# A change to a kernel

A Trainium2 kernel in Tile. Each change is traced through the code before it is run; then its result is given, and at the end why.

## The inputs

From the reference program:

~~~python
D_MODEL = 1024
BATCH = 1
SEQ = 256
DEPTH = 2
MEM_LEN = 256
HEAD_DIM = 64
MIX_WIDTH = 2 * D_MODEL
SSD_WIDTH = MIX_WIDTH // 2
RWKV_WIDTH = MIX_WIDTH - SSD_WIDTH
SSD_HEADS = SSD_WIDTH // HEAD_DIM
SSD_GROUPS = 2
SSD_STATE = 128
SSD_CONV = 4
SSD_CHUNK = 128
SSD_XBC = SSD_WIDTH + 2 * SSD_GROUPS * SSD_STATE
SSD_IN = SSD_WIDTH + SSD_XBC + SSD_HEADS
RWKV_HEADS = RWKV_WIDTH // HEAD_DIM
RWKV_DECAY_LORA = 64
RWKV_ICLR_LORA = 64
RWKV_GATE_LORA = 128
RWKV_IN = 3 * RWKV_WIDTH + RWKV_DECAY_LORA + RWKV_ICLR_LORA + RWKV_GATE_LORA
EVEN_IN = SSD_IN + RWKV_IN
MOBA_HEADS = D_MODEL // HEAD_DIM
MOBA_BLOCK = 256
MOBA_TOPK = 3
MOBA_QBLOCK = 128
XATTN_HEADS = 4
XATTN_HEAD_DIM = D_MODEL // XATTN_HEADS
FFN_RAW = -(-8 * D_MODEL // 3)
FFN_HIDDEN = -(-FFN_RAW // 256) * 256
N_EVEN = (DEPTH + 1) // 2
N_ODD = DEPTH // 2
DEEPNORM_ALPHA = (2 * DEPTH) ** 0.25
DEEPNORM_BETA = (8 * DEPTH) ** -0.25
LN_EPS = 1e-5
RMS_EPS = 1e-5
RWKV_LNX_EPS = 64e-5
GRID_W = 64
def setup_inputs(seed=0):
    out = dict(first_inputs(seed))
    for name, value in second_inputs(seed + 1).items():
        if name != "x":
            out[name + "_2"] = value
    return out
def setup_inputs(seed=0):
    import zlib
    import numpy as np
    out = dict(_drawn_inputs(seed))
    spreads = {}
    factors = {'ada_b_2': 3.432,
     'norm_mix_2': 6.793,
     'norm_ffn_2': 6.605,
     'conv_b1_2': 8.0,
     'conv_dw_b_2': 8.0,
     'conv_norm_2': 8.0}
    for name, (base, spread) in spreads.items():
        noise = np.random.default_rng([zlib.crc32(name.encode()), seed]).standard_normal(out[name].shape)
        drawn = base * np.exp(spread * noise) if base else spread * noise
        out[name] = jnp.asarray(drawn.astype(out[name].dtype))
    for name, factor in factors.items():
        out[name] = (out[name] * factor).astype(out[name].dtype)
    return out
~~~

## The kernel

This version passes the check below. Parts that the changes do not touch are left out, as marked.

~~~python
import math
from contextlib import ExitStack, contextmanager
import numpy as np
import concourse.bass as bass
import concourse.tile as tile
from concourse import mybir
F32 = mybir.dt.float32
F32R = mybir.dt.float32r
AF = mybir.ActivationFunctionType
OP = mybir.AluOpType
AX = mybir.AxisListType
PSUM = bass.MemoryType.PSUM
ALPHA = math.sqrt(2.0)
RC = math.exp(-0.5)
NPE = ((8,8,8,8,8,10,14,22), (4, 4, 5, 7, 9, 11, 12, 13))
ADA0 = (0, 2, 4, 6)
GAP0 = (4, 4, 4)
# ... lines 18 to 27 stand in the diff
def fm_units(w, order=None):
    k, n = w.shape
    u = w.reshape(k // 128, 128, n // 128, 128).transpose(2, 1, 0, 3)
# ... lines 31 to 33 left out
def tm_units(w):
    k, n = w.shape
    u = w.reshape(k // 256, 2, 128, n // 512, 512).transpose(3, 0, 2, 1, 4)
    return np.ascontiguousarray(u).reshape(n // 512, k // 256, 128, 1024)
# ... lines 38 to 61 left out
CONST = {}
# ... lines 63 to 115 left out
def layout(inp):
    I = {k: np.asarray(v) for k, v in inp.items()}
# ... lines 118 to 122 left out
    we = I["even_w_in"][0]
    rw = 2576
    wl, al, gl = we[:, rw + 3072 : rw + 3136], we[:, rw + 3136 : rw + 3200], we[:, rw + 3200 : rw + 3328]
    out["w_lora"] = fm_units(np.concatenate([wl, al, gl], 1))
    order = [s * 8 + p for p in range(8) for s in range(3)]
# ... lines 128 to 134 stand in the diff
    out["g2"] = np.ascontiguousarray(I["rwkv_g2"][0])
    w = I["odd_w_qkv"][0]
    out["w_oqk"] = fm_units(np.ascontiguousarray(w[:, :2048]), [s * 8 + p for p in range(8) for s in range(2)])
    out["w_ov"] = tm_units(np.ascontiguousarray(w[:, 2048:]))
    out["w_oo"] = tm_units(I["odd_w_out"][0])
    for L in range(2):
# ... lines 141 to 178 left out
    for g, names in (("c1", _C1), ("c2", _C2), ("c3", _C3), ("c4", _C4)):
        out[g] = np.concatenate([arr[n] for n in names], 1)
# ... lines 181 to 194 stand in the diff
        nc.scalar.activation(hi, raw, AF.Copy)
        lo = pool.tile([128, 1024], F32R, tag="lo", bufs=n, name="wlo")
        if self.pool_every and self.count % self.pool_every == 0:
            nc.gpsimd.tensor_tensor(lo, raw, hi, OP.subtract)
# ... lines 199 to 210 stand in the diff
        l = p.tile([128, 8, 256], F32R, tag=tag + "l", bufs=bufs, name=name + "l")
        return h, l
    def t(self, shape, tag, bufs=1, dtype=F32):
        return self.tmp.tile(shape, dtype, tag=self.tag + tag, bufs=bufs, name=self.tag + tag)
class Kern:
    def __init__(self, tc, A, tap=None, stop=None):
        self.tc, self.nc, self.A = tc, tc.nc, A
        self.tap = tap or (lambda *a: None)
        self.stop = stop
        self.after = self.last = self.pending = None
        self.kv = {}
# ... lines 222 to 224 left out
        with tc.high_priority(offset=tc.cur_priority - base):
# ... lines 226 to 229 left out
    def col(self, name, i=0, n=1):
        off = COLS[name][0] + i
        return self.cols[:, off : off + n]
# ... lines 233 to 235 left out
    def split(self, src, hi, lo, pool=False):
# ... lines 237 to 244 left out
    def mm(self, ps, a, b, start, stop):
        i = self.nc.tensor.matmul(ps, a, b, start=start, stop=stop)
        if self.after is not None:
            self.tc.add_manual_dep(i.ins, self.after, ORDER, reason="filler")
            self.after = None
        else:
            self.last = i.ins.name
    def mm_fm(self, ps, w, xh, xl, nk=8):
        wh, wl = w
# ... lines 254 to 258 left out
    def mm_tm(self, pss, w, ah, al, kt, first, last):
        wh, wl = w
        for t in range(2):
            s = slice(t * 128, (t + 1) * 128)
            for kk in range(2):
                k = kt + kk
                bh, bl = wh[:, kk * 512 : (kk + 1) * 512], wl[:, kk * 512 : (kk + 1) * 512]
                self.mm(pss[t], ah[:, k, s], bh, first and kk == 0, False)
                self.mm(pss[t], ah[:, k, s], bl, False, False)
                self.mm(pss[t], al[:, k, s], bh, False, last and kk == 1)
    def load_after(self, out, ap, env, n):
        i = self.nc.sync.dma_start(out, ap)
        self.tc.add_manual_dep(i.ins, env.loads[n], ORDER, reason="order")
    def fill_gap(self, work, n):
        last = self.last
        with self.prio(1000000):
            for _ in range(n):
                self.after = last
                if next(work, None) is None:
                    break
        self.after, self.last = None, last
    def weave(self, work, n, left=None):
        if left:
            n = min(n, left[0])
# ... lines 283 to 295 stand in the diff
        for i in range(2):
            for t in range(2):
                nc.tensor.transpose(ps[:, i, t * 128 : (t + 1) * 128], x[:, t, (2 * q + i) * 128 : (2 * q + i + 1) * 128], self.ident)
        self.split(ps, ah[:, 2 * q : 2 * q + 2, :], al[:, 2 * q : 2 * q + 2, :])
    def ln_add(self, env, nh, pss, alpha, first=True, last=True):
        nc, x = self.nc, self.x
        for t in range(2):
            xs = x[:, t, nh * 512 : (nh + 1) * 512]
            nc.vector.scalar_tensor_tensor(xs, xs, alpha if first else 1.0, pss[t], OP.mult, OP.add)
            if last:
                nc.vector.bn_stats(self.st[:, t, nh, :], xs)
    def ln_finish(self, env, idx, eps, transpose=True):
# ... lines 308 to 311 left out
        for t in range(2):
# ... lines 313 to 316 left out
            rs = env.t([128, 1], "rs", 2)
            self.rsqrt(rs, ve, 1)
            st.append((mv[:, 0:1], rs))
        for h in range(2):
            s = slice(h * 512, (h + 1) * 512)
            for t in range(2):
                mu, rs = st[t]
# ... lines 324 to 339 left out
        g = self.lnpool.tile([128, 1024], F32, tag="lng", name="lng")
        b = self.lnpool.tile([128, 1024], F32, tag="lnb", name="lnb")
# ... lines 342 to 345 left out
    def ffn_up(self, env, wu, p, xh, xl, hh, hl):
# ... lines 347 to 350 left out
        th = env.t([128, 2, 256], "tt", env.ntt)
        nc.scalar.activation(th, pg, AF.Tanh, scale=0.5)
# ... lines 353 to 358 left out
        self.split(h, hh, hl, pool=True)
    def ffn(self, env, wu, wd, xh, xl, add, between=lambda p: None):
        pss = [[env.tp_tile([128, 512], "dn") for _ in range(2)] for _ in range(2)]
        def up(p):
            h = env.hid.tile([128, 2, 2, 256], F32R, tag="hid", bufs=2, name="hid")
            self.ffn_up(env, wu, p, xh, xl, h[:, 0], h[:, 1])
            return h
        h = up(0)
        for p in range(11):
            hn = up(p + 1) if p < 10 else None
            between(p)
            for nh in range(2):
                self.mm_tm(pss[nh], env.load(wd[nh, p]), h[:, 0], h[:, 1], 0, p == 0, p == 10)
            h = hn
        for nh in range(2):
            add(nh, pss[nh])
    def ffn_parts(self, env, wu, wd, xh, xl, add):
        for p0 in range(0, 11, 2):
            n = min(2, 11 - p0)
            hid = env.hid.tile([128, 2, 4, 256], F32R, tag="hid", name="hid")
# ... lines 379 to 389 stand in the diff
            nc.sync.dma_start(wdt, A["w_dt"])
            wdh, wdl = T([128, 8, 16], "wdh", dtype=F32R), T([128, 8, 16], "wdl", dtype=F32R)
# ... lines 392 to 426 left out
            for g in range(2):
                bc = []
                xs = T([128, 2, 512], "xs")
                for i in range(6):
# ... lines 431 to 433 left out
                    self.mm_fm(pp, env.load(A["w_xbc"][6 * g + i]), xh, xl)
                    ti = (8 + g, 10 + g)[i] if i < 2 else 4 * g + i - 2
                    u = T([128, 256], "cu%d" % i if i < 2 else "cu", 1 if i < 2 else 2)
                    nc.scalar.activation(u, pp, AF.Identity, scale=self.col("cw", ti * 4 + 3), bias=self.col("cb", ti))
# ... lines 438 to 444 stand in the diff
                        bc.append(u)
                    else:
                        pt = env.tp_tile([128, 2, 128], "pxt")
                        for c in range(2):
                            nc.tensor.transpose(pt[:, c, :], u[:, c * 128 : (c + 1) * 128], self.ident)
# ... lines 450 to 457 left out
                for c in range(2):
                    s = slice(c * 128, (c + 1) * 128)
                    nc.tensor.matmul(pc[:, c, :], B2[:, s], C2[:, s], start=True, stop=True)
                nc.vector.tensor_tensor(cbm, pc, trq[:, None, :].to_broadcast([128, 2, 128]), OP.mult)
                pt = env.tp_tile([128, 128], "pbt")
# ... lines 463 to 469 stand in the diff
                prev = T([128, 512], "prev")
                nc.scalar.activation(prev, pst, AF.Copy, scale=0.25)
                for c in range(2):
                    py = env.acc_tile([128, 8, 64], "py")
                    for q in range(2):
# ... lines 475 to 479 left out
                        for j in range(4):
                            h = 8 * g + 4 * q + j
                            nc.scalar.activation(rl[:, j, :], pg[:, j, :], AF.Relu, scale=-1.0, bias=ac[:, c, h : h + 1])
                        nc.scalar.activation(rl, rl, AF.Exp, scale=-1.0)
                        nc.vector.tensor_tensor(rl, rl, cbm[:, c, :][:, None, :].to_broadcast([128, 4, 128]), OP.mult)
# ... lines 485 to 527 stand in the diff
        nc = self.nc
        e, s, s2, p = [pool.tile(shape, F32, tag="sp%d" % i, name="sp%d" % i) for i in range(4)]
# ... lines 530 to 541 left out
    def rwkv(self, env, xh, xl, pq):
        nc, A = self.nc, self.A
        with ExitStack() as es:
            rp = es.enter_context(self.tc.tile_pool(name="rwkv", bufs=1))
            def T(shape, tag, bufs=1, dtype=F32):
                return rp.tile(shape, dtype, tag=tag, bufs=bufs, name=tag)
# ... lines 548 to 551 left out
            omu, hw0, ha0, hka, oka, _ = [cv[:, a:b] for a, b in ((0, 26), (26, 34), (34, 42), (42, 50), (50, 58), (58, 66))]
            nc.vector.tensor_scalar(omu, self.col("mu", 0, 26), -1.0, 1.0, op0=OP.mult, op1=OP.add)
            nc.vector.tensor_scalar(hw0, self.col("w0", 0, 8), 0.5, None, op0=OP.mult)
# ... lines 555 to 581 left out
            G = [dict() for _ in range(8)]
            def front(p):
                g, tp = G[p], env.tp_tile
                fs = slice(p * 128, (p + 1) * 128)
# ... lines 586 to 619 left out
                rs = T([128, 4], "rs")
# ... lines 621 to 627 left out
                nc.vector.scalar_tensor_tensor(kn, k, self.col("kk", p), pr, OP.mult, OP.mult)
# ... lines 629 to 662 left out
            def inverse(*ps):
                n, u4 = len(ps), 4 * len(ps)
                def tq(shape, name):
                    return pq.tile(shape, F32, tag="T", bufs=tbufs, name=name)
                am = T([128, u4, 64], "ex", n)
                b32, b64 = bmat
                for half, hs in ((1, slice(0, 64)), (0, slice(64, 128))):
                    mm = lambda m: self.cst(m)[hs, :][:, None, :].to_broadcast([64, 4, 64])
# ... lines 671 to 686 left out
                for half, hs in ((1, slice(0, 64)), (0, slice(64, 128))):
                    mm = lambda m: self.cst(m)[hs, :][:, None, :].to_broadcast([64, 4, 64])
# ... lines 689 to 730 left out
                g["py"] = py = pq.tile([128, 2, 2, 64], F32, tag="y", name="py")
# ... lines 732 to 764 left out
            def post(p):
                g, tp = G[p], env.tp_tile
# ... lines 767 to 774 left out
                yt = T([128, 256], "yt")
# ... lines 776 to 804 left out
    def mem_kv(self, env, pool, L):
# ... lines 806 to 812 stand in the diff
        vm = pool.tile([128, 2, 1024], F32, tag="vm", name="vm")
        self.kv[L] = km, vm
        for j in range(4):
            ps = env.acc_tile([128, 2, 256], "pk")
            for i in range(2):
                self.mm_fm(ps[:, i, :], env.load(A["w_xk%d" % L][2 * j + i]), mh, ml)
                if i:
                    nc.scalar.activation(km[:, 2 * j : 2 * j + 2, :], ps, AF.Copy)
                yield True
        for nh in range(2):
            pss = [env.acc_tile([128, 512], "dn") for _ in range(2)]
            for j in range(4):
                self.mm_tm(pss, env.load(A["w_xv%d" % L][nh, j]), mh, ml, 2 * j, j == 0, j == 3)
                if j == 3:
# ... lines 827 to 833 stand in the diff
        with ExitStack() as es:
            ap = es.enter_context(self.tc.tile_pool(name="xat%d" % L, bufs=1))
            def T(shape, tag, bufs=1, dtype=F32):
                return ap.tile(shape, dtype, tag=tag, bufs=bufs, name=tag)
# ... lines 838 to 845 left out
                ps = env.tp_tile([128, 2, 256], "ps")
# ... lines 847 to 865 left out
            for h in range(4):
                q, qn = qn, proj(h + 2) if h < 2 else None
# ... lines 868 to 873 stand in the diff
        s = s.rearrange("p a b -> p (a b)") if len(s.shape) == 3 else s
        n = len(parts)
        mx = T([128, n], "mx", bufs)
# ... lines 877 to 881 left out
        for sl, j in parts:
            nc.scalar.activation(P[:, sl], s[:, sl], AF.Exp, bias=mx[:, j : j + 1], scale=scale, accum_out=sm[:, j : j + 1])
        rc = T([128, n], "rc", bufs)
        nc.vector.reciprocal(rc, sm)
        if not norm:
            return P, rc
# ... lines 888 to 894 stand in the diff
            ap = es.enter_context(self.tc.tile_pool(name="moba", bufs=1))
            def T(shape, tag, bufs=1, dtype=F32):
                return ap.tile(shape, dtype, tag=tag, bufs=bufs, name=tag)
# ... lines 898 to 915 left out
                    ps = env.tp_tile([128, 384], "ps")
# ... lines 917 to 938 left out
            for p in range(8):
                qk, qkn = qkn, proj(p + 2) if p < 6 else None
# ... lines 941 to 955 stand in the diff
                for kk in range(2):
                    k, s = 2 * kp + kk, slice(kk * 512, kk * 512 + 512)
# ... lines 958 to 964 stand in the diff
                    nc.tensor.matmul(pt[:, i, :], self.adr[:, i * 128 : (i + 1) * 128], self.sum2[0:36], start=True, stop=True)
                o = 4 * n
                nc.vector.tensor_tensor(m[:, o : o + 4, :], pt, self.col("adab", L * 48 + o, 4)[:, :, None].to_broadcast([128, 4, 2]), OP.add)
                if n % 6 == 3:
# ... lines 969 to 974 stand in the diff
        th = pool.tile([128, 1024], F32, tag="junk", name="junk")
        for c in range(n):
            nc.sync.dma_start(self.crow[:, c, :], self.A["crow"][c : c + 1, :].to_broadcast([128, 1024]))
            nc.scalar.activation(th, self.crow[:, c, :], AF.Tanh, scale=0.5)
            nc.vector.scalar_tensor_tensor(self.crow[:, c, :], th, 1.0, self.crow[:, c, :], OP.add, OP.mult)
        return th
    def ada_sums(self, env, L, mods, conds):
        nc, A = self.nc, self.A
        m, gm = mods
# ... lines 984 to 990 stand in the diff
                if n == 8 * j + 7:
                    p = m[:, 8 * j : 8 * j + 8, 0:nc_]
                    nc.vector.tensor_tensor(p, p, self.col("adab", L * 48 + 8 * j, 8)[:, :, None].to_broadcast([128, 8, nc_]), OP.add)
# ... lines 994 to 997 left out
    def ada_flush(self):
        if self.pending:
            self.pending()
        self.pending = None
    def gate(self, env, mods, tile0, j, pool, tag):
        nc = self.nc
        g = pool.tile([128, 1024], F32, tag=tag, name=tag)
        for h in range(2):
            ps = env.tp_tile([128, 512], "pgt")
            for i in range(4):
                c = mods[:, tile0 + 4 * h + i, j : j + 1]
                nc.tensor.matmul(ps[:, i * 128 : (i + 1) * 128], c.to_broadcast([128, 128]), self.ident, start=True, stop=True)
            nc.scalar.activation(g[:, h * 512 : (h + 1) * 512], ps, AF.Copy, scale=0.5)
        return g
    def modulate(self, env, x, gm, sh, j):
        nc = self.nc
        ah, al = env.act_pair("mod")
        rs = []
# ... lines 1016 to 1025 left out
        def turn(q):
            ps = env.tp_tile([128, 2, 256], "xt")
            for i in range(2):
                n = 2 * q + i
# ... lines 1030 to 1036 stand in the diff
        for t in range(2):
            nc.tensor.matmul(pb[:, t * 128 : (t + 1) * 128], rs[t].to_broadcast([128, 128]), self.ident, start=True, stop=True)
# ... lines 1039 to 1052 left out
    def gated_add(self, env, x, g, nh, pss):
        nc = self.nc
        s = slice(nh * 512, (nh + 1) * 512)
        for t in range(2):
            tm = env.t([128, 512], "tt", env.ntt)
            nc.vector.tensor_tensor(tm, pss[t], g[:, s], OP.mult)
            (nc.gpsimd if t and nh == 0 else nc.vector).tensor_tensor(x[:, t, s], x[:, t, s], tm, OP.add)
    def finish(self, env, g, nh, pss):
        self.gated_add(env, self.x, g, nh, pss)
# ... lines 1062 to 1068 stand in the diff
        def proj(i):
            ps = env.acc_tile([128, 2, 256], "pc1")
            for j in range(2):
                self.mm_fm(ps[:, j, :], env.load(A["w_c1"][2 * i + j]), xh, xl)
            th = env.t([128, 2, 256], "tt", env.ntt)[:, 0, :]
# ... lines 1074 to 1084 left out
        def taps_pe(i, u):
            pt = env.tp_tile([128, 256], "pcv")
            n = npe[i]
            ds = [diag(i, j) for j in range(min(n, ndg))]
            for j in range(n):
# ... lines 1090 to 1110 stand in the diff
            pt = env.tp_tile([128, 2, 128], "pcy")
            for t in range(2):
                nc.tensor.transpose(pt[:, t, :], y[:, t * 128 : (t + 1) * 128], self.ident)
            nc.scalar.activation(yt[:, :, i * 128 : (i + 1) * 128], pt, AF.Copy)
        u, un = proj(0), proj(1)
        y = taps_pe(0, u)
        for i in range(8):
# ... lines 1118 to 1125 stand in the diff
            st = T([128, 2, 6], "cst", 2)
            for h in range(2):
                nc.vector.bn_stats(st[:, h, :], yt[:, t, h * 512 : (h + 1) * 512])
# ... lines 1129 to 1132 left out
            rs = T([128, 1], "crs", 2)
            self.rsqrt(rs, ve, 1)
            nc.vector.tensor_scalar(yt[:, t, :], yt[:, t, :], mv[:, 0:1], rs, op0=OP.subtract, op1=OP.mult)
        ah, al = env.act_pair("cv")
        for j in range(4):
# ... lines 1138 to 1141 left out
            th = env.t([128, 2, 256], "tt", env.ntt)
            for i in range(2):
                n = 2 * j + i
                nc.scalar.activation(th[:, i, :], ps[:, i, :], AF.Tanh, scale=self.hcn[:, n : n + 1])
            nc.vector.tensor_scalar(th, th, 1.0, None, op0=OP.add)
            for i in range(2):
                n = 2 * j + i
# ... lines 1149 to 1155 stand in the diff
        nd = pool.tile([128, 8], F32, tag="nd", name="nd")
        nc.vector.tensor_scalar(nd[:, 0:4], self.row("df"), -1.0, None, op0=OP.mult)
# ... lines 1158 to 1161 left out
    def decay_head(self, T, lg, h):
        nc = self.nc
        D = T([128, 4, 256], "D")
        def table(n):
            t = T([128, 512], "tab", 2)
            _, off, w = CONST[n]
# ... lines 1168 to 1183 left out
        nc, A = self.nc, self.A
# ... lines 1185 to 1194 left out
        for nh in range(4):
# ... lines 1196 to 1202 left out
    def retention(self, env, pool, xh, xl, lg, g):
        nc, A = self.nc, self.A
        def T(shape, tag, bufs=1, dtype=F32):
            return pool.tile(shape, dtype, tag=tag, bufs=bufs, name=tag)
# ... lines 1207 to 1212 left out
        for h in range(4):
# ... lines 1214 to 1248 left out
            for t in range(2):
# ... lines 1250 to 1258 left out
                rs = T([128, 1], "rr", 2)
# ... lines 1260 to 1269 left out
        for nh in range(2):
# ... lines 1271 to 1275 left out
    def run(self):
        tc, nc, A = self.tc, self.nc, self.A
        with ExitStack() as top:
            def pool(st, name, side="left", **kw):
                return st.enter_context(tc.tile_pool(name=name, bufs=1, side=side, **kw))
            self.keep = keep = pool(top, "keep")
            self.small = pool(top, "small")
            act = pool(top, "act")
            wp = pool(top, "w")
# ... lines 1285 to 1296 stand in the diff
            for _ in range(WARM):
# ... lines 1298 to 1304 stand in the diff
            nc.sync.dma_start(c1, A["c1"])
            self.ct = {"c1": c1}
            self.ident = self.cst("ident")
# ... lines 1308 to 1325 left out
            hp = keep.tile([128, 24], F32, name="hp")
            self.hcn, self.hb1 = hp[:, 0:8], hp[:, 8:24]
# ... lines 1328 to 1405 stand in the diff
                        h = self.modulate(fill, xc, g1[:, 0], sh(m1, 0), 1)
                    work = self.ret_ctx(fill, kcp, *h)
                    self.fill_gap(work, GAPS[0])
                xh, xl = self.ln_finish(main, 6 * L + 2, 1e-5)
# ... lines 1410 to 1421 stand in the diff
                self.tap("x_ffn%d" % L, self.x)
            mid.close()
            main.tmp = pool(top, "tmp2")
            gp = pool(top, "gp")
            with ExitStack() as st:
# ... lines 1427 to 1434 stand in the diff
                xh, xl = self.modulate(main, self.x, g1[:, 0], sh(m1, 0), 0)
                gm = self.gate(main, m1, 16, 0, gp, "g")
                self.fill_gap(work, 99)
                self.retention(main, rp, xh, xl, lg, gm)
# ... lines 1439 to 1441 left out
            gf = self.gate(main, m1, 40, 0, gp, "g")
# ... lines 1443 to 1448 left out
    A = {k[3:]: nc.dram_tensor(k, v.shape, mybir.dt.from_np(v.dtype), kind="ExternalInput").ap() for k, v in arrays.items()}
# ... lines 1450 to 1454 left out
~~~

## The check

Each version is built for the chip and then run in the instruction-level simulator with its race detector on. The run must end, and the outputs must be finite and agree with the reference within bounds. A version can fail by a data race, a semaphore race, a deadlock, NaN or inf, wrong values, a read of memory that it has not written, or a refusal by the build. The simulator fills memory that was never written with NaN and refuses most reads of bytes that still belong to an earlier tile. Tile gives a tile its slot at its first write; tiles of one tag take their slots in the order in which the code first writes them, while other ready work may be reordered; a deadlock over slots is found when the kernel is built.

## Change 1, to the kernel above

~~~diff
--- before.py
+++ after.py
@@ -18,10 +18,13 @@
 ADA1, ADA1N = (3, 2), (32, 16)
 LNP, MODP = 1, 0
 PEV = (0, 2)
+PEV0 = (3, 2)
+WV = (1, 2, 2, 2, 2)
 NDG = (8, 2)
 NPL = ((4,4,4,4,4,4,4,1), (4,) * 8)
 WARM = 8
-EARLY = 2
+EARLY = (2, 2)
+LOADS = (8, 8, 4)
 ORDER = mybir.DependencyInfo(mybir.DependencyClass.NoSync, mybir.DependencyReason.DATA)
 GAPS = (2, 8, (0, 0, 1, 1, 1, 2, 2, 3), 5)
 TCKW = dict(schedule_with_timeline_sim=True)
@@ -128,7 +131,7 @@
     out["w_rkv"] = fm_units(np.ascontiguousarray(we[:, rw : rw + 3072]), order)
     order = [t for g in range(2) for t in (8 + g, 10 + g, 4 * g, 4 * g + 1, 4 * g + 2, 4 * g + 3)]
     out["w_xbc"] = fm_units(np.ascontiguousarray(we[:, 1024:2560]), order)
-    out["w_z"] = tm_units(np.ascontiguousarray(we[:, :1024]))
+    out["w_z"] = np.ascontiguousarray(we[:, :1024].reshape(2, 4, 128, 4, 256).transpose(3, 0, 2, 1, 4)).reshape(4, 2, 128, 1024)
     out["w_dt"] = np.ascontiguousarray(we[:, 2560:2576].reshape(8, 128, 16).transpose(1, 0, 2)).reshape(128, 128)
     out["w_eo"] = tm_units(I["even_w_out"][0])
     out["w2a2"] = np.concatenate([I["rwkv_w2"][0], I["rwkv_a2"][0]], 0)
@@ -181,14 +184,18 @@
     return {k: np.ascontiguousarray(v) for k, v in out.items()}
 class Env:
     def __init__(self, K, wpool, acc, tp, act, tmp, tag, pool_every):
-        self.K, self.wpool, self.more = K, wpool, None
+        self.K, self.ring = K, wpool
         self.acc, self.tp, self.act, self.tmp, self.tag = acc, tp, act, tmp, tag
-        self.pool_every, self.count = pool_every, 0
+        self.pool_every, self.count, self.turn = pool_every, 0, 0
         self.hid, self.ntt, self.loads = None, 4, []
     def load(self, ap):
         nc = self.K.nc
         self.count += 1
-        pool, n = (self.more, 1) if self.more and self.count % 3 == 0 else (self.wpool, 2)
+        i, n = self.count % sum(n for _, n in self.ring), 0
+        for pool, n in self.ring:
+            if i < n:
+                break
+            i -= n
         raw = pool.tile([128, 1024], F32, tag="raw", bufs=n, name="wraw")
         self.loads.append(nc.sync.dma_start(raw, ap).ins.name)
         hi = pool.tile([128, 1024], F32R, tag="hi", bufs=n, name="whi")
@@ -199,12 +206,19 @@
         else:
             nc.vector.tensor_tensor(lo, raw, hi, OP.subtract)
         return hi, lo
+    def raw(self):
+        pool, n = self.ring[0]
+        return pool.tile([128, 1024], F32, tag="raw", bufs=n, name="wraw")
     def acc_tile(self, shape, name="acc"):
-        p, tag, bufs = self.acc
-        return p.tile(shape, F32, tag=tag, bufs=bufs, name=name)
+        return self.bank(self.acc, shape, name)
     def tp_tile(self, shape, name="tp"):
-        p, tag, bufs = self.tp
-        return p.tile(shape, F32, tag=tag, bufs=bufs, name=name)
+        return self.bank(self.tp, shape, name)
+    def bank(self, where, shape, name):
+        p, tags, bufs = where
+        if isinstance(tags, tuple):
+            self.turn += 1
+            tags = tags[self.turn % len(tags)]
+        return p.tile(shape, F32, tag=tags, bufs=bufs, name=name)
     def act_pair(self, name="act"):
         p, tag, bufs = self.act
         h = p.tile([128, 8, 256], F32R, tag=tag + "h", bufs=bufs, name=name + "h")
@@ -283,13 +297,18 @@
             left[0] -= n
         for _ in range(n):
             next(work, None)
-    def down(self, env, ap, ah, al, done, kp0=0, nkp=None):
+    def down(self, *a, **k):
+        for _ in self.down_units(*a, **k):
+            pass
+    def down_units(self, env, ap, ah, al, done, kp0=0, nkp=None):
         nkp = nkp or ap.shape[1] - kp0
         for nh in range(2):
             pss = [env.acc_tile([128, 512], "dn") for _ in range(2)]
             for j in range(nkp):
                 self.mm_tm(pss, env.load(ap[nh, kp0 + j]), ah, al, 2 * j, j == 0, j == nkp - 1)
-            done(nh, pss)
+                if j == nkp - 1:
+                    done(nh, pss)
+                yield "down"
     def to_fm(self, env, q, x, ah, al):
         nc = self.nc
         ps = env.tp_tile([128, 2, 256], "xt")
@@ -379,11 +398,12 @@
             hh, hl = hid[:, 0], hid[:, 1]
             for p in range(n):
                 self.ffn_up(env, wu, p0 + p, xh, xl, hh[:, 2 * p : 2 * p + 2, :], hl[:, 2 * p : 2 * p + 2, :])
-            self.down(env, wd, hh, hl, add, kp0=p0, nkp=n)
+                yield "up"
+            yield from self.down_units(env, wd, hh, hl, add, kp0=p0, nkp=n)
     def ssd(self, env, xh, xl):
         nc, A = self.nc, self.A
         with ExitStack() as es:
-            sp = es.enter_context(self.tc.tile_pool(name="ssd", bufs=1))
+            sp = es.enter_context(self.tc.tile_pool(name="ssd", bufs=1, side="right"))
             def T(shape, tag, bufs=1, dtype=F32):
                 return sp.tile(shape, dtype, tag=tag, bufs=bufs, name=tag)
             wdt = T([128, 128], "wdt")
@@ -438,7 +458,7 @@
                     for j in range(3):
                         sh = 3 - j
                         nc.vector.scalar_tensor_tensor(u[:, sh:], pp[:, : 256 - sh], self.col("cw", ti * 4 + j), u[:, sh:], OP.mult, OP.add)
-                    th = T([128, 256], "cth", 2)
+                    th = T([128, 256], "cth")
                     nc.scalar.activation(th, u, AF.Tanh, scale=0.5)
                     nc.vector.scalar_tensor_tensor(u, th, 1.0, u, OP.add, OP.mult)
                     if i < 2:
@@ -463,7 +483,7 @@
                 nc.tensor.transpose(pt, B2[:, 0:128], self.ident)
                 bt = T([128, 128], "bt")
                 nc.scalar.activation(bt, pt, AF.Copy)
-                xdd = T([128, 512], "xdd")
+                xdd = T([128, 512], "tmp", 2)
                 nc.gpsimd.tensor_tensor(xdd.rearrange("p (h i) -> p h i", h=8), xd[:, 0, :].rearrange("p (h i) -> p h i", h=8), dst[:, hs][:, :, None].to_broadcast([128, 8, 64]), OP.mult)
                 pst = env.tp_tile([128, 512], "pst")
                 nc.tensor.matmul(pst, bt, xdd, start=True, stop=True)
@@ -485,43 +505,52 @@
                         for j in range(4):
                             hh = 4 * q + j
                             nc.tensor.matmul(py[:, hh, :], rl[:, j, :], xd[:, c, hh * 64 : (hh + 1) * 64], start=True, stop=True)
-                    y = T([128, 8, 64], "y", 2)
+                    if c == 0:
+                        Y = T([128, 2, 512], "y")
+                    y = Y[:, c, :].rearrange("p (h i) -> p h i", h=8)
                     xr = xs[:, c, :].rearrange("p (h i) -> p h i", h=8)
                     nc.gpsimd.tensor_tensor(y, xr, self.row("d")[:, hs][:, :, None].to_broadcast([128, 8, 64]), OP.mult)
                     nc.vector.tensor_tensor(y, y, py, OP.add)
                     if c == 1:
                         po = env.tp_tile([128, 8, 64], "po")
                         nc.tensor.matmul(po.rearrange("p h i -> p (h i)"), C2[:, 128:256], prev, start=True, stop=True)
-                        yo = T([128, 8, 64], "yo")
+                        yo = T([128, 512], "tmp", 2).rearrange("p (h i) -> p h i", h=8)
                         nc.vector.tensor_tensor(yo, po, eac[:, hs][:, :, None].to_broadcast([128, 8, 64]), OP.mult)
                         nc.gpsimd.tensor_tensor(y, y, yo, OP.add)
-                    if c == 0:
-                        y0 = y
                 self.tap("yssd0_%d" % g, y)
-                if g == 0:
-                    ng = T([128, 1024], "ng")
-                    self.load_after(ng, A["lnp"][12:13, :].to_broadcast([128, 1024]), env, 4)
-                pz = [env.acc_tile([128, 512], "pz") for _ in range(2)]
-                for j in range(4):
-                    self.mm_tm(pz, env.load(A["w_z"][g, j]), xh, xl, 2 * j, j == 0, j == 3)
-                for c, y in ((0, y0), (1, y)):
-                    z = T([128, 512], "z", 2)
-                    nc.scalar.activation(z, pz[c], AF.Tanh, scale=0.5)
-                    nc.vector.scalar_tensor_tensor(z, z, 1.0, pz[c], OP.add, OP.mult)
-                    yf = y.rearrange("p h i -> p (h i)")
-                    nc.gpsimd.tensor_tensor(yf, yf, z, OP.mult)
+                ng = T([128, 512], "ng")
+                self.load_after(ng, A["lnp"][12:13, g * 512 : (g + 1) * 512].to_broadcast([128, 512]), env, -1)
+                for q in range(2):
+                    pz = env.acc_tile([128, 2, 256], "pz")
+                    for j in range(2):
+                        wh, wl = env.load(A["w_z"][2 * g + q, j])
+                        for kk in range(4):
+                            k, w = 4 * j + kk, slice(kk * 256, kk * 256 + 256)
+                            for c in range(2):
+                                t = slice(c * 128, c * 128 + 128)
+                                self.mm(pz[:, c, :], xh[:, k, t], wh[:, w], k == 0 and c == 0, False)
+                                self.mm(pz[:, c, :], xh[:, k, t], wl[:, w], False, False)
+                                self.mm(pz[:, c, :], xl[:, k, t], wh[:, w], False, k == 7)
+                    z = T([128, 2, 256], "tmp", 2)
+                    nc.scalar.activation(z, pz, AF.Tanh, scale=0.5)
+                    nc.vector.scalar_tensor_tensor(z, z, 1.0, pz, OP.add, OP.mult)
+                    yq = Y[:, :, q * 256 : (q + 1) * 256]
+                    nc.gpsimd.tensor_tensor(yq, yq, z, OP.mult)
+                for c in range(2):
+                    yf = Y[:, c, :]
+                    z = T([128, 512], "tmp", 2)
                     ss = T([128, 1], "ss", 2)
                     nc.scalar.activation(z, yf, AF.Square, accum_out=ss)
                     ve = T([128, 1], "ve", 2)
                     nc.vector.tensor_scalar(ve, ss, 1.0 / 512, 4e-5, op0=OP.mult, op1=OP.add)
                     rs = T([128, 1], "rs", 2)
                     self.rsqrt(rs, ve, 1)
-                    nc.vector.scalar_tensor_tensor(yf, yf, rs, ng[:, g * 512 : (g + 1) * 512], OP.mult, OP.mult)
+                    nc.vector.scalar_tensor_tensor(yf, yf, rs, ng, OP.mult, OP.mult)
                 for j in range(2):
                     pt = env.tp_tile([128, 2, 256], "pyt")
                     for i in range(2):
-                        for c, yy in ((0, y0), (1, y)):
-                            nc.tensor.transpose(pt[:, i, c * 128 : (c + 1) * 128], yy[:, 2 * (2 * j + i) : 2 * (2 * j + i) + 2, :].rearrange("p h i -> p (h i)"), self.ident)
+                        for c in range(2):
+                            nc.tensor.transpose(pt[:, i, c * 128 : (c + 1) * 128], Y[:, c, (2 * j + i) * 128 : (2 * j + i) * 128 + 128], self.ident)
                     o = 4 * g + 2 * j
                     self.split(pt, yh[:, o : o + 2, :], yl[:, o : o + 2, :])
     def softplus(self, pool, out, x, shape):
@@ -806,7 +835,7 @@
         nc, A = self.nc, self.A
         mh, ml = env.act_pair("mem")
         for j in range(2):
-            m = env.wpool.tile([128, 1024], F32, tag="raw", bufs=2, name="wraw")
+            m = env.raw()
             nc.sync.dma_start(m, A["memT"][:, j * 1024 : (j + 1) * 1024])
             self.split(m.rearrange("p (k t) -> p k t", k=4), mh[:, 4 * j : 4 * j + 4, :], ml[:, 4 * j : 4 * j + 4, :])
         km = pool.tile([128, 8, 256], F32, tag="km", name="km")
@@ -827,7 +856,7 @@
                     for t in range(2):
                         nc.vector.tensor_copy(vm[:, t, nh * 512 : (nh + 1) * 512], pss[t])
                 yield True
-    def xattn(self, env, L, xh, xl):
+    def xattn(self, env, L, xh, xl, between):
         nc, A = self.nc, self.A
         km, vm = self.kv[L]
         oh, ol = env.act_pair("xo")
@@ -868,6 +897,7 @@
                 Pn = scores(h + 1, q) if h < 3 else None
                 values(h, P)
                 P = Pn
+                between(h)
         self.down(env, A["w_xo%d" % L], oh, ol, lambda nh, pss: self.ln_add(env, nh, pss, ALPHA))
     def softmax(self, T, s, parts, norm, scale=1.0, bufs=2):
         nc = self.nc
@@ -888,7 +918,7 @@
         for sl, j in parts:
             nc.vector.tensor_scalar(P[:, sl], P[:, sl], rc[:, j : j + 1], None, op0=OP.mult)
         return P
-    def moba(self, env, xh, xl):
+    def moba(self, env, xh, xl, between):
         nc, A = self.nc, self.A
         oh, ol = env.act_pair("mo")
         with ExitStack() as es:
@@ -941,15 +971,17 @@
                 nxt = scores(qk) if p < 7 else None
                 values(p, pr)
                 pr = nxt
+                between(p)
         self.down(env, A["w_oo"], oh, ol, lambda nh, pss: self.ln_add(env, nh, pss, ALPHA))
     def ada_init(self, L):
         m = self.keep.tile([128, 48, 2], F32, tag="mods%d" % L, name="mods")
         gm = self.keep.tile([128, 2, 8, 2], F32, tag="gm%d" % L, name="gm")
         return m, gm
-    def ada(self, env, L, mods, j):
+    def ada(self, env, L, mods):
         nc, A = self.nc, self.A
         m, gm = mods
-        for n in (2 * j, 2 * j + 1):
+        for n in range(12):
+            j = n // 2
             ps = env.acc_tile([4, 512], "pad")
             for kp in range(4):
                 wh, wl = env.load(A["w_ada%d" % L][n, kp])
@@ -958,7 +990,7 @@
                     nc.tensor.matmul(ps, self.cond[:, k, :], wh[:, s], start=(k == 0), stop=False)
                     nc.tensor.matmul(ps[0:2], self.cond[:, k, 0:2], wl[:, s], start=False, stop=(k == 7))
             self.ada_flush()
-            def columns(n=n, ps=ps):
+            def columns(n=n, j=j, ps=ps):
                 self.split(ps, self.adr[0:4], self.adr[32:36])
                 pt = env.acc_tile([128, 4, 2], "padt")
                 for i in range(4):
@@ -969,6 +1001,8 @@
                     q = n // 6
                     nc.vector.scalar_tensor_tensor(gm[:, q], m[:, 8 * j : 8 * j + 8, :], 1.0, self.col(("nm", "nf")[q], L * 8, 8)[:, :, None].to_broadcast([128, 8, 2]), OP.add, OP.mult)
             self.pending = columns
+            yield True
+        self.ada_flush()
     def ada_rows(self, pool, n):
         nc = self.nc
         self.crow = pool.tile([128, n, 1024], F32, name="crow")
@@ -984,7 +1018,7 @@
         for j in range(6):
             nc_ = conds[j]
             for n in range(8 * j, 8 * j + 8):
-                raw = env.wpool.tile([128, 1024], F32, tag="raw", bufs=2, name="wraw")
+                raw = env.raw()
                 nc.sync.dma_start(raw, A["w_ada%d" % L][n])
                 for c in range(nc_):
                     nc.vector.scalar_tensor_tensor(raw if c == nc_ - 1 else self.junk, raw, 0.5, self.crow[:, c, :], OP.mult, OP.mult, accum_out=m[:, n, c : c + 1])
@@ -1030,7 +1064,7 @@
                 for t in range(2):
                     nc.tensor.transpose(ps[:, i, t * 128 : (t + 1) * 128], x[:, t, n * 128 : (n + 1) * 128], self.ident)
             return ps
-        ahead = min(env.tp[2] - 1, 3)
+        ahead = min(env.tp[2] * (len(env.tp[1]) if isinstance(env.tp[1], tuple) else 1) - 1, 3)
         pss = [turn(q) for q in range(ahead)]
         rb = env.t([128, 256], "rb")
         pb = env.tp_tile([128, 256], "prb")
@@ -1062,7 +1096,7 @@
         s = slice(nh * 512, (nh + 1) * 512)
         for t in range(2):
             self.nc.sync.dma_start(self.A["out"][t, :, s], self.x[:, t, s])
-    def conv(self, env, pool, yt, xh, xl, x, gate, npe, npl, ndg, between=None):
+    def conv(self, env, pool, yt, xh, xl, x, gate, npe, npl, ndg, early):
         nc, A = self.nc, self.A
         def T(shape, tag, bufs=1, dtype=F32):
             return pool.tile(shape, dtype, tag=tag, bufs=bufs, name=tag)
@@ -1090,21 +1124,21 @@
                 dg = ds[j] if j < ndg else diag(i, j)
                 nc.tensor.matmul(pt, dg, u[:, j : j + 256], start=(j == 0), stop=(j == n - 1))
             a = T([128, 256], "cva", 2)
-            if EARLY == 2:
+            if early == 2:
                 nc.scalar.activation(a, pt, AF.Identity, bias=self.col("dwb", i))
             for j in range(n, n + npl[i]):
-                p = a if j == n and EARLY < 2 else T([128, 256], "cvm")
-                nc.scalar.activation(p, u[:, j : j + 256], AF.Identity, scale=self.col("dw", 31 * i + j), bias=self.col("dwb", i) if j == n and EARLY < 2 else 0.0)
-                if j > n or EARLY == 2:
+                p = a if j == n and early < 2 else T([128, 256], "cvm")
+                nc.scalar.activation(p, u[:, j : j + 256], AF.Identity, scale=self.col("dw", 31 * i + j), bias=self.col("dwb", i) if j == n and early < 2 else 0.0)
+                if j > n or early == 2:
                     nc.gpsimd.tensor_tensor(a, a, p, OP.add)
-            if EARLY == 1:
+            if early == 1:
                 nc.vector.tensor_tensor(a, a, pt, OP.add)
             return pt, a
         def taps_dve(i, u, y):
             pt, a = y
             for j in range(npe[i] + npl[i], 31):
                 nc.vector.scalar_tensor_tensor(a, u[:, j : j + 256], self.col("dw", 31 * i + j), a, OP.mult, OP.add)
-            if not EARLY:
+            if not early:
                 nc.vector.tensor_tensor(a, a, pt, OP.add)
             return a
         def put_tm(i, y):
@@ -1118,8 +1152,7 @@
             u2 = proj(i + 2) if i < 6 else None
             yn = taps_pe(i + 1, un) if i < 7 else None
             y = taps_dve(i, u, y)
-            if between:
-                between(i)
+            yield "tile", i
             put_tm(i, y)
             u, un, y = un, u2, yn
         for t in range(2):
@@ -1149,7 +1182,8 @@
                 nc.vector.scalar_tensor_tensor(th[:, i, :], ps[:, i, :], self.col("cn", n), th[:, i, :], OP.mult, OP.mult)
             self.split(th, ah[:, 2 * j : 2 * j + 2, :], al[:, 2 * j : 2 * j + 2, :])
         g = gate()
-        self.down(env, A["w_c2"], ah, al, lambda nh, pss: self.gated_add(env, x, g, nh, pss))
+        yield "norm"
+        yield from self.down_units(env, A["w_c2"], ah, al, lambda nh, pss: self.gated_add(env, x, g, nh, pss))
     def decays(self, pool):
         nc = self.nc
         lg = pool.tile([128, 8], F32, tag="lg", name="lg")
@@ -1285,12 +1319,10 @@
             fw, fact = pool(top, "fw", "right"), pool(top, "fact", "right")
             pf = pool(top, "psumf", space=PSUM)
             ev = top.enter_context(ExitStack())
-            es = ev.enter_context(ExitStack())
-            pe = pool(es, "psume", space=PSUM)
-            main = Env(self, wp, (pe, "acc", 3), (pe, "tp", 3), (act, "a", 2), None, "m", 3)
-            fill = Env(self, fw, (pf, "fil", 2), (pf, "fil", 2), (fact, "a", 1), None, "f", 2)
+            pe = pool(ev, "psumr", space=PSUM)
+            main = Env(self, [(wp, 1)], (pe, "acc", 1), (pe, "tp", 2), (act, "a", 2), None, "m", PEV0[0])
+            fill = Env(self, [(fw, 2)], (pf, "f0", 1), (pf, "f1", 1), (fact, "a", 1), None, "f", PEV0[1])
             self.main, self.fill = main, fill
-            main.more = pool(es, "w0")
             self.mhalf = keep.tile([128, 16], F32, name="mhalf")
             nc.vector.memset(self.mhalf, -0.5)
             pz = main.tp_tile([128, 256], "pwarm")
@@ -1298,7 +1330,7 @@
                 nc.tensor.matmul(pz, self.mhalf[:, 0:1].to_broadcast([128, 128]), self.mhalf[:, 0:1].to_broadcast([128, 256]), start=True, stop=True)
             xh, xl = main.act_pair("x0")
             for j in range(2):
-                m = wp.tile([128, 1024], F32, tag="raw", bufs=2, name="wraw")
+                m = fill.raw()
                 nc.sync.dma_start(m, A["xT"][:, j * 1024 : (j + 1) * 1024])
                 self.split(m.rearrange("p (k t) -> p k t", k=4), xh[:, 4 * j : 4 * j + 4, :], xl[:, 4 * j : 4 * j + 4, :])
             c1 = keep.tile([128, CONST["c1"]], F32, name="c1")
@@ -1328,78 +1360,84 @@
             for o, n, w in ((self.hcn, "cn", 8), (self.hb1, "b1", 16)):
                 nc.vector.tensor_scalar(o, self.col(n, 0, w), 0.5, None, op0=OP.mult)
             sh = lambda m, o: m[:, o : o + 8, :]
-            def layer0(env, x, j, gp, yt, npe, ffn, between=None, gap=lambda: None):
+            def conv0(env, x, j, gp, cp, yt):
                 h = self.modulate(env, x, g0[:, 0], sh(m0, 0), j)
-                self.conv(env, gp, yt, *h, x, lambda: self.gate(env, m0, 16, j, gp, "g"), npe, NPL[j], NDG[j], between)
-                self.ada_flush()
-                gap()
-                self.tap(("x2_mid", "h_mid")[j], x)
+                yield "mod"
+                yield from self.conv(env, cp, yt, *h, x, lambda: self.gate(env, m0, 16, j, gp, "g"), NPE[j], NPL[j], NDG[j], EARLY[j])
+            def ffn0(env, x, j, gp):
                 h = self.modulate(env, x, g0[:, 1], sh(m0, 24), j)
                 gf = self.gate(env, m0, 40, j, gp, "g")
-                ffn(env, A["w_gu0"], A["w_gd0"], *h, lambda nh, pss: self.gated_add(env, x, gf, nh, pss))
-                self.tap(("x2_0", "h0")[j], x)
+                return A["w_gu0"], A["w_gd0"], *h, lambda nh, pss: self.gated_add(env, x, gf, nh, pss)
+            (m0, g0), (m1, g1) = self.ada_init(0), self.ada_init(1)
             xc = keep.tile([128, 2, 1024], F32, name="xc")
-            fs = ev.enter_context(ExitStack())
-            (m0, g0), (m1, g1) = self.ada_init(0), self.ada_init(1)
             with self.prio(1000000):
+                self.ssd(fill, xh, xl)
+                nc.sync.dma_start(self.x, A["x"])
+                self.tap("yssdh", self.yssd[0].bitcast(F32))
+                self.tap("yssdl", self.yssd[1].bitcast(F32))
+                fill.acc = fill.tp = (pf, ("f0", "f1"), 1)
+                self.down(fill, A["w_eo"], *self.yssd, lambda nh, pss: self.ln_add(fill, nh, pss, ALPHA, True, False), kp0=0, nkp=4)
+                fs = top.enter_context(ExitStack())
                 f2 = pool(fs, "fact2", "right")
                 cx = pool(fs, "cx", "right")
                 fill.tmp = pool(fs, "ftmp", "right")
-                yt = f2.tile([128, 2, 1024], F32, tag="hid", name="yt")
                 fill.hid, fill.ntt = f2, 3
-                for j in range(2):
-                    self.ada(fill, 0, (m0, g0), j)
-                self.ada_flush()
-                self.load_after(xc, A["ctx"], fill, 8)
-                layer0(fill, xc, 1, cx, yt, NPE[1], self.ffn_parts, lambda i: [self.ada(fill, 0, (m0, g0), q) for q in range(2, 6) if ADA0[q - 2] == i])
-                fs.close()
-                fill.pool_every = PEV[0]
                 k0 = top.enter_context(ExitStack())
                 k0p = pool(k0, "kv0", "right")
-                for _ in self.mem_kv(fill, k0p, 0):
-                    pass
-            self.ssd(main, xh, xl)
-            self.load_after(self.x, A["x"], main, 8)
-            self.tap("yssdh", self.yssd[0].bitcast(F32))
-            self.tap("yssdl", self.yssd[1].bitcast(F32))
-            self.down(main, A["w_eo"], *self.yssd, lambda nh, pss: self.ln_add(main, nh, pss, ALPHA, True, False), kp0=0, nkp=4)
-            es.close()
-            main.more = None
-            pe = pool(es, "psumr", space=PSUM)
-            main.acc, main.tp = (pe, "acc", 1), (pe, "tp", 2)
+                fill.pool_every = PEV[0]
+                kvw, adw = self.mem_kv(fill, k0p, 0), self.ada(fill, 0, (m0, g0))
+                for _ in range(16):
+                    next(kvw, None)
+                    next(adw, None)
+                for w in (kvw, adw):
+                    for _ in w:
+                        pass
+                nc.sync.dma_start(xc, A["ctx"])
             self.rwkv(main, xh, xl, pe)
             self.tap("yrwh", self.yrw[0].bitcast(F32))
             self.tap("yrwl", self.yrw[1].bitcast(F32))
             ev.close()
             pp = pool(top, "psum", space=PSUM)
             main.acc, main.tp = (pp, "acc", 2), (pp, "tp", 4)
-            main.more = pool(top, "w1")
+            main.ring = [(wp, 1), (pool(top, "w1"), 2)]
             mid = top.enter_context(ExitStack())
-            kvp = pool(mid, "kv")
-            main.hid = pool(mid, "hid")
             self.lnpool = pool(mid, "lnp")
             main.tmp = pool(mid, "tmp")
+            cs_ = top.enter_context(ExitStack())
+            cvp = pool(cs_, "cvc", "right")
+            yt = f2.tile([128, 2, 1024], F32, tag="hid", name="yt")
+            ctxw = conv0(fill, xc, 1, cx, cvp, yt)
+            fill.pool_every = PEV[1]
             self.ln_params(0)
-            self.down(main, A["w_eo"], *self.yrw, lambda nh, pss: self.ln_add(main, nh, pss, ALPHA, False, True), kp0=4, nkp=4)
-            fill.pool_every = PEV[1]
-            work = self.mem_kv(fill, kvp, 1)
-            self.fill_gap(work, GAP0[0])
+            self.weave(ctxw, WV[0])
+            for _ in self.down_units(main, A["w_eo"], *self.yrw, lambda nh, pss: self.ln_add(main, nh, pss, ALPHA, False, True), kp0=4, nkp=4):
+                pass
+            self.weave(ctxw, WV[1])
             xh, xl = self.ln_finish(main, 0, 1e-5)
             self.tap("x_mix0", self.x)
+            work = None
             for L in range(2):
                 if L == 1:
                     self.ln_params(6)
-                    self.moba(main, xh, xl)
+                    self.moba(main, xh, xl, lambda p: self.weave(ctxw, WV[4]))
+                    self.weave(ctxw, 999)
+                    fs.close()
+                    k1 = top.enter_context(ExitStack())
+                    work = self.mem_kv(fill, pool(k1, "kv1", "right"), 1)
                     self.fill_gap(work, 99)
                     xh, xl = self.ln_finish(main, 6, 1e-5)
                     self.tap("x_mix1", self.x)
                 self.ln_params(6 * L + 2)
-                self.xattn(main, L, xh, xl)
+                self.xattn(main, L, xh, xl, lambda h: L == 0 and self.weave(ctxw, WV[2]))
                 if L == 0:
+                    self.weave(ctxw, 999)
+                    self.tap("h_mid", xc)
+                    cs_.close()
                     k0.close()
+                    ctxw = self.ffn_parts(fill, *ffn0(fill, xc, 1, cx))
                     ada1 = self.ada_sums(fill, 1, (m1, g1), (2, 2, 1, 1, 1, 1))
-                    self.fill_gap(work, GAP0[1])
                 if L == 1:
+                    k1.close()
                     kcp = pool(top, "kc", "right")
                     with self.prio(1000000), ExitStack() as st:
                         fill.tmp = pool(st, "ftmp2", "right")
@@ -1410,12 +1448,18 @@
                 self.tap("x_xa%d" % L, self.x)
                 self.ln_params(6 * L + 4)
                 sums = ExitStack()
+                main.hid = pool(sums, "hid")
                 self.junk = self.ada_rows(pool(sums, "sums"), 2 - L)
                 left = [ADA1N[L]]
-                self.ffn(main, A["w_f%d" % L], A["w_d%d" % L], xh, xl, lambda nh, pss: self.ln_add(main, nh, pss, 2 * ALPHA), lambda p: self.weave(ada1, ADA1[L], left))
+                def between(p):
+                    self.weave(ada1, ADA1[L], left)
+                    if L == 0:
+                        self.weave(ctxw, WV[3])
+                self.ffn(main, A["w_f%d" % L], A["w_d%d" % L], xh, xl, lambda nh, pss: self.ln_add(main, nh, pss, 2 * ALPHA), between)
                 self.weave(ada1, left[0])
                 sums.close()
-                self.fill_gap(work, (GAP0[2], GAPS[1])[L])
+                if L == 1:
+                    self.fill_gap(work, GAPS[1])
                 out = self.ln_finish(main, 6 * L + 4, 4e-5, transpose=(L == 0))
                 if L == 0:
                     xh, xl = out
@@ -1427,8 +1471,13 @@
                 cvp = pool(st, "cvp")
                 main.hid = pool(st, "hid2")
                 yt = cvp.tile([128, 2, 1024], F32, name="yt")
-                layer0(main, self.x, 0, cvp, yt, NPE[0], self.ffn, lambda i: self.fill_gap(work, GAPS[2][i]),
-                       lambda: self.fill_gap(work, GAPS[3]))
+                for u in conv0(main, self.x, 0, cvp, cvp, yt):
+                    if u[0] == "tile":
+                        self.fill_gap(work, GAPS[2][u[1]])
+                self.fill_gap(work, GAPS[3])
+                self.tap("x2_mid", self.x)
+                self.ffn(main, *ffn0(main, self.x, 0, cvp))
+                self.tap("x2_0", self.x)
             with ExitStack() as st:
                 rp = pool(st, "ret")
                 lg = self.decays(gp)
~~~

### Trace

1. The hunks in order.
 - Constants: `EARLY` becomes a pair; `PEV0`, `WV` and `LOADS` are new.
 - `layout`: `w_z` is regrouped as 4 column blocks of 256 by 2 row halves.
 - `Env`: `ring` replaces `wpool`/`more`. `raw()` is new. `bank()` alternates tags by `turn` when the tag entry is a tuple.
 - `down` becomes a driver of `down_units`; `ffn_parts` yields.
 - `ssd`: pool on the right side; `cth` has one buffer; `xdd`, `yo` and `z` share tag "tmp" (2); `Y` holds both chunks; `ng` is [128, 512]; `pz` is one [128, 2, 256] bank.
 - `mem_kv` and `ada_sums` use `env.raw()`; `xattn` and `moba` take `between`.
 - `ada` becomes a generator over n = 0..11, yielding after each.
 - `modulate`: `ahead` counts tuple tags. `conv`: generator with an `early` argument.
 - `run`: main gets ring `[(wp, 1)]`, acc 1, tp 2; fill gets ring `[(fw, 2)]` and PSUM tags "f0" and "f1", one buffer each. `ssd` and the first `down` move to fill. `mem_kv` and `ada` are interleaved on fill. The context stream is woven into the main one.

2. `w_z` indices. `reshape(2, 4, 128, 4, 256).transpose(3, 0, 2, 1, 4)` gives [block, j, partition, kk, column]. `A["w_z"][2 * g + q, j]` is [128, 1024], and slice `kk*256` is row block k = 4j+kk. For g=1, q=1, j=1, kk=3: block 3, k=7, columns 768..1023, which matches `Y[:, :, 256:512]` of group 1. The layout is right.

3. Does the second half of `pz` accumulate onto stale data? Only `k == 0 and c == 0` starts. The Trainium skill's PSUM page says a first_mm clears the written bits of the whole 2 KiB bank on the quadrants written, and a matmul without it overwrites where the bit is clear. c=0 covers 128 partitions, so all four quadrants clear; c=1 at k=0 then overwrites columns 256..511 and sets their bits, and its later matmuls add. Closed by that bit rule and the disjoint columns.

4. `load` with ring `[(wp, 1), (w1, 2)]`: count%3 = 0 selects wp; 1 leaves i=0 and selects w1; 2 leaves i=1 and selects w1. With `[(fw, 2)]`, i is 0 or 1, always fw with 2 buffers each of raw, hi and lo. The `n` inside `sum` is local to the generator. No undefined name.

5. `ssd` on one acc bank and one tp bank. In the printed lines `pst` is drained by `prev` before `pg` or `po` is needed. `py` sits in f0 while `po` sits in f1. Each `pz` is one tile, read by the Tanh and the multiply before the next `pz`. "tmp" users come in code order: xdd, yo, z, z, z, z, each consumed before two more are written. Lines 392-426 and 450-457 are left out; nothing printed shows two tiles of one tag held together.

6. `fill.acc = fill.tp = (pf, ("f0", "f1"), 1)`. In `down`, two successive `acc_tile` calls raise `turn` by one each and get different banks. Both are read by `done` before the next pair is needed, and nothing is interleaved there. The `w_eo` call closes.

7. Now the interleaving: `for _ in range(16): next(kvw, None); next(adw, None)`. Both generators draw from fill: two PSUM banks and two slots each of hi and lo. `mem_kv` makes 8 steps for keys (4 j × 2 i), then 8 for values (2 nh × 4 j); `yield True` stands inside each inner loop, so its tiles stay live across yields. `ada` makes 12 steps.

8. First trips. With some starting parity call the banks A and B. kvw step 1: pk0=A. adw step 1: pad0=B, columns pending. kvw step 2 finishes pk0 and copies it. adw step 2: pad1=A; `ada_flush` splits pad0; padt0=B. kvw step 3: pk1=A, which needs pad1 read. The reader is `self.split(ps, ...)` of columns(1), traced in adw step 3. Is this a cycle? That split needs only pad1's matmuls and `self.adr` free after columns(0); neither depends on pk1 or on a later weight. As ready work it may go first. padt1=A then needs pk1 drained, by kvw step 4.

9. Does a weight block kvw step 4? Its load follows pad2's four loads. pad2=B needs padt0 read, which happens, so pad2's matmuls run and free hi/lo. pk1 finishes, padt1 runs. A middle trip: adw step 6, pad5 needs split(pad4), which needs `adr` free after columns(3), whose padt3=B needs pk2, finished with the load of kvw step 6, ahead of pad5's loads. The key half drains.

10. kvw step 9 enters the value loop: `pss = [env.acc_tile([128, 512], "dn") for _ in range(2)]`. The two calls take consecutive turns, so one dn has f0 and the other f1. j=0 writes both through `mm_tm`. The only reads are under `if j == 3`, the `nc.vector.tensor_copy(vm...)` lines, so both banks stay held until kvw step 12.

11. adw step 9 is n=8: `ps = env.acc_tile([4, 512], "pad")`. It gets f0 or f1, both with one buffer and both held by a dn. Its first matmul must wait for that dn's copy at j=3. Can j=1..3 overtake it? The code makes four `env.load(A["w_ada0"][8, kp])` calls before kvw step 10 loads `w_xv0[0, 1]`. The tiles of kp=0 and kp=1 take the two hi and two lo slots; they are released only by pad8's matmuls. kp=2 waits for kp=0's slot, kp=3 for kp=1's, and the j=1 hi tile comes after all four in the same tag, which is written in code order.

12. Is there an escape? The ring of fill has only fw, 2 buffers, so no third pool. main's banks are not used by fill. Parity does not matter, since the two dn tiles cover both tags. High priority on the block changes neither tag order nor slot count. The pending columns(7) needs pad7, written earlier, and frees no dn. So the chain closes: pad8 waits for dn's bank; dn's copy waits for j=3's matmuls; j=1's weight waits for pad8's weights to be freed; they wait for pad8's matmul.

13. Remaining places. `xc` is loaded by `nc.sync.dma_start(xc, A["ctx"])` before `conv0` reads it. `self.x` is loaded before the first `ln_add`. In `conv`, `early` is 2 for both streams, so the bias path writes `a` before the taps. `g0`, `m0` are bound by `ada_init` before use. None precedes the interleaved block's slot problem.

14. Weighing. The cycle over PSUM tags f0/f1 and the fw hi/lo slots follows from tag order alone and holds on every schedule; slot cycles are found when the kernel is built, ahead of any simulated value. The `pz` bits and the `w_z` layout close. The forecast is a deadlock over slots at the build, at n=8 of `ada` against the first value pair of `mem_kv`.

Verdict before the run: it deadlocks (chance of passing: 4 in 100).

### Result

The version deadlocked.

~~~text
DeadlockException: Deadlock detected!
Tile cvu_5927 (needed by I-5928, InstMemset from kernel.py::1111) is waiting for a slot of tag 'cvu' (without tag= or offset=, a tile's tag is its name) of pool 'cvc' (bufs=3); all of that tag's slots are held by cvu_5642, cvu_5710, cvu_5805.
Tile cvd_5721 (needed by I-5722, InstActivation from kernel.py::1117) is waiting for a slot of tag 'cvd' (without tag= or offset=, a tile's tag is its name) of pool 'cvc' (bufs=2); all of that tag's slots are held by cvd_5715, cvd_5717.
Tile lng_7604 (needed by I-7606, InstDMACopy from kernel.py::361) is waiting for a slot of tag 'lng' (without tag= or offset=, a tile's tag is its name) of pool 'lnp' (bufs=1); all of that tag's slots are held by lng_6037.
Tile lnb_7605 (needed by I-7607, InstDMACopy from kernel.py::362) is waiting for a slot of tag 'lnb' (without tag= or offset=, a tile's tag is its name) of pool 'lnp' (bufs=1); all of that tag's slots are held by lnb_6038.
Tile wraw_7283 (needed by I-7284, InstDMACopy from kernel.py::200) is waiting for a slot of tag 'raw' of pool 'w1' (bufs=2); all of that tag's slots are held by wraw_7223, wraw_7247.
Tile whi_7225 (needed by I-7226, InstActivation from kernel.py::202) is waiting for a slot of tag 'hi' of pool 'w1' (bufs=2); all of that tag's slots are held by whi_7171, whi_7189.
Tile wraw_7629 (needed by I-7630, InstDMACopy from kernel.py::200) is waiting for a slot of tag 'raw' of pool 'w' (bufs=1); all of that tag's slots are held by wraw_7265.
Tile whi_7267 (needed by I-7268, InstActivation from kernel.py::202) is waiting for a slot of tag 'hi' of pool 'w' (bufs=1); all of that tag's slots are held by whi_7207.
Tile padt_2092 (needed by I-2093, InstMatmult from kernel.py::997) is waiting for a slot of tag 'f1' of pool 'psumf' (bufs=1); all of that tag's slots are held by dn_2030.
[cut]
~~~

## Trying a fix

Step 11 found it: the value pair `dn` fills f0 and f1 until j=3, while `ada` is woven between. `padt_2092` waiting on f1 (bufs=1), held by `dn_2030`, is that chain's column part. The `cvu`, `cvd`, `lng`, `lnb`, `w` and `w1` waits are likely downstream. The message is cut.

~~~diff
--- before.py
+++ after.py
@@ -1387,8 +1387,8 @@
                 fill.pool_every = PEV[0]
                 kvw, adw = self.mem_kv(fill, k0p, 0), self.ada(fill, 0, (m0, g0))
-                for _ in range(16):
+                for _ in range(8):
                     next(kvw, None)
                     next(adw, None)
-                for w in (kvw, adw):
+                for w in (adw, kvw):
                     for _ in w:
                         pass
~~~

Eight rounds cover exactly the 4 x 2 key steps, whose `pk` needs one bank and drains every second step. Steps 9 to 12 of `ada` and its flush then end before a `dn` pair is written, so nothing asks for f0 or f1 between a pair's first write and its copies. The weaving of keys with `ada` stays. The risk is a later fault hidden by this one, in left-out lines that alternate the two single banks in `modulate` or `ret_ctx`. Chance of passing: 66 in 100.

The patched version stopped with an error in the simulator.

~~~text
RuntimeError: I-612: start=False matmul into pz_554 outside an open accumulation group in that PSUM bank (none started, already stopped, or the data belongs to another group): missing start=True?
~~~

### A second try, on top of the first

The first try closed its fault: the build passes, and a fault the deadlock hid now shows. I-612 is a matmul into `pz_554`. After `pz`, each `env.load` takes six numbers and each row half 24 matmuls: 555 to 560, 561 to 584, 585 to 590, 591 to 614. The last six are k=7: 609 to 611 for c=0, 612 to 614 for c=1. The third c=0 matmul, 611, passes `k == 7` as stop and closes the one group of the bank; 612, with start=False, follows it. Step 3 checked only the start. Both chunks share the single start at c=0, so they need a single stop, on the last matmul of c=1. A second start at c=1 would clear the bits of c=0. The printed `ada` also closes a wider tile by one stop.

~~~diff
--- before.py
+++ after.py
@@ -531,5 +531,5 @@
                                 self.mm(pz[:, c, :], xh[:, k, t], wh[:, w], k == 0 and c == 0, False)
                                 self.mm(pz[:, c, :], xh[:, k, t], wl[:, w], False, False)
-                                self.mm(pz[:, c, :], xl[:, k, t], wh[:, w], False, k == 7)
+                                self.mm(pz[:, c, :], xl[:, k, t], wh[:, w], False, k == 7 and c == 1)
                     z = T([128, 2, 256], "tmp", 2)
                     nc.scalar.activation(z, pz, AF.Tanh, scale=0.5)
~~~

The group opened by k=0, c=0 now stays open through all 48 matmuls and closes on the last one, before the Tanh reads `pz`. The sums are unchanged, since stop alters no data. `ada` already reads four rows after a stop on two, so the c=0 columns should count as closed too. What remains is that the simulator had reached only `ssd`; values, reads and races in the later woven stream are still untested. Chance of passing: 73 in 100.

The patched version passed the check.

The run confirms both hunks together in the simulator; no run tested the stop hunk alone, and none was on a chip. The first try's patch cures the deadlock and gives up weaving the value half with the last four `ada` steps. The second try's patch only quiets the check: by the Trainium skill's PSUM page `last_mm` acts as 0x0 on trn2, so the matmuls compute the same sums. The left-out lines of `modulate` and `ret_ctx` built without a deadlock.

## Why change 1 failed

The deciding rule comes from the code and the slot order stated with the check: a tile that stays live over a `yield` keeps its bank while the other generator asks for one, and here the weights of that other generator take the slots ahead of those whose matmuls would end the hold. Before the change `ada` never met a live value pair: it had run to its end before `mem_kv` was driven.

The second fault is one of group bookkeeping, and its rule comes from the simulator's message: a matmul with start=False must fall in a group that is open in its bank. The change put two chunks, interleaved, into one bank with one start and a stop for each chunk. Before it, each chunk had its own `pz` tile, and `mm_tm` gave each one start and one stop. The sums were right by the written bits, as step 3 argues.

On a chip. The build stops while the instructions are being ordered, so no program exists and nothing reaches a chip.

The trace in hindsight. Steps 10 to 12, which decided the deadlock, hold. Step 12 dismissed the pending `columns(7)` because it "frees no dn"; that is true, yet its `padt` is the wait the message names, on the second bank. Step 5 rested on left-out lines, and step 8 on the unseen body of `split`; neither carried the forecast. The trace named no second fault. Step 3 reads the written bits rightly but does not ask where the group is stopped, and step 14 then counted the `pz` bits as closed. The deadlock at the build hid this from the first run. The patched version passed with both places mended.

To carry over. When two generators sharing a small set of single-buffer tags are interleaved, list which tiles stay held at every yield, and check whether the other generator's next tile and weight loads stand ahead of the release. When interleaved sums share one start in a bank, put the one stop on the last matmul of all of them.
